# A change to a kernel

A Trainium2 kernel in raw Bass. Each change is traced through the code before it is run; then its result is given, and at the end why.

## The inputs

From the reference program:

~~~python
D_MODEL = 2048
BATCH = 1
SEQ = 256
DEPTH = 1
DEC_BATCH = 8
DEC_SEQ = 4
PAST_LEN = 1024
PAGE_SIZE = 128
HEAD_DIM = 128
N_MIX_HEADS = D_MODEL // HEAD_DIM
MEM_HEADS = 4
FOX_HEADS = (N_MIX_HEADS - MEM_HEADS) // 2
HGRN_HEADS = N_MIX_HEADS - MEM_HEADS - FOX_HEADS
FOX_W = FOX_HEADS * HEAD_DIM
HGRN_W = HGRN_HEADS * HEAD_DIM
MEM_W = MEM_HEADS * HEAD_DIM
MIX_W = FOX_W + HGRN_W + MEM_W
IN_W = 3 * FOX_W + FOX_HEADS + 4 * HGRN_W + MEM_W
MEM_TOKENS = 256
Q_BLOCK = 128
HGRN_CHUNK = 64
N_GROUPS = 4
EXPERTS_PER_GROUP = 8
N_EXPERTS = N_GROUPS * EXPERTS_PER_GROUP
EXPERT_FF = D_MODEL // 4
TOP_K = 2
MOE_BLOCK = 128
EPS = 1e-6
FOX_FORGET_BIAS = 2.0
kernel_name = 'hymba_fox_hgrn2_hier_moe_step'
~~~

The reference program's inputs, by name, type and shape:

~~~text
x_prompt: float32 [1, 256, 2048]
x_sample: float32 [8, 4, 2048]
cache_fox_k: float32 [1, 80, 128, 6, 128]
cache_fox_v: float32 [1, 80, 128, 6, 128]
cache_fox_logf: float32 [1, 80, 128, 6]
cache_mem_k: float32 [1, 8, 256, 4, 128]
cache_mem_v: float32 [1, 8, 256, 4, 128]
state_hgrn: float32 [1, 8, 6, 128, 128]
page_table: int32 [8, 8]
mem_prompt: float32 [1, 256, 2048]
g_attn_norm: float32 [1, 2048]
w_in: float32 [1, 2048, 5894]
b_fox_f: float32 [1, 6]
g_fox_q: float32 [1, 128]
g_fox_k: float32 [1, 128]
lb_logits: float32 [2, 768]
g_hgrn_out: float32 [1, 128]
g_mem_norm: float32 [1, 2048]
w_mem_kv: float32 [1, 2048, 1024]
g_mem_q: float32 [1, 128]
g_mem_k: float32 [1, 128]
w_out: float32 [1, 2048, 2048]
g_ffn_norm: float32 [1, 2048]
w_router_group: float32 [1, 2048, 4]
b_router_group: float32 [1, 4]
w_router_expert: float32 [1, 2048, 32]
b_router_expert: float32 [1, 32]
w_gate_e: float32 [1, 32, 2048, 512]
w_up_e: float32 [1, 32, 2048, 512]
w_down_e: float32 [1, 32, 512, 2048]
~~~

## The kernel

This version passes the check below. Parts that the changes do not touch are left out, as marked.

~~~python
from contextlib import ExitStack
import concourse.bass as bass
from concourse import mybir
D = 2048
P = 128
KC = D // P
SEQ = 256
NB, NL = 8, 4
NS = NB * NL
T = SEQ + NS
TILES = [(0, P), (P, P), (SEQ, NS)]
MEM = 256
HF, HG, HM = 6, 6, 4
FW, MW = HF * P, HM * P
IN_W = 7 * FW + HF + MW
FF_COL = 3 * FW
NPG, PG = 8, 128
HB = 4 * HF
POOL = 80
PAST = NPG * PG
# ... lines 21 to 29 left out
HQ, HFG, HI, HGT, FQ, FK, FV, MQ = 0, 6, 12, 18, 24, 30, 36, 42
NBLK = 46
NN = HF + HF + HM + HM + HG
# ... lines 33 to 36 left out
FRONT = 4480
# ... lines 38 to 40 left out
def build(nc, x_prompt, x_sample, cache_fox_k, cache_fox_v, cache_fox_logf, cache_mem_k, cache_mem_v,
# ... lines 42 to 48 left out
    ds = bass.ds
    x_tok_d = [x_prompt[0, 0:P, :], x_prompt[0, P:SEQ, :], x_sample.rearrange("b l d -> (b l) d")]
    mem_tok_d = [mem_prompt[0, 0:P, :], mem_prompt[0, P:MEM, :]]
    w_in_d = w_in[0].rearrange("(k p) n -> p k n", p=P)
    w_kv_d = w_mem_kv[0].rearrange("(k p) n -> p k n", p=P)
    w_out_d = w_out[0].rearrange("(k p) n -> p k n", p=P)
# ... lines 55 to 63 left out
    k_pages = cache_fox_k[0].rearrange("g t h d -> g t (h d)")
    v_pages = cache_fox_v[0].rearrange("g t h d -> g t (h d)")
    ctx = ExitStack()
    with ctx:
# ... lines 68 to 96 left out
        def view(off, *dims):
            n = 1
            for d in dims:
                n *= d
            a = arena[:, off:off + n]
            if len(dims) == 2:
                return a.rearrange("p (a b) -> p a b", b=dims[1])
            if len(dims) == 3:
                return a.rearrange("p (a b c) -> p a b c", b=dims[1], c=dims[2])
            return a
        RAW = 0
        CAT = RAW + NBLK * T
        MRAW = CAT + KC * T
        MTOK = MRAW + 8 * MEM
        TOK = MTOK + 2 * 1024
        WORK = TOK + 9 * FW
        raw = view(RAW, NBLK, T)
# ... lines 114 to 117 left out
        cat = view(CAT, KC, T)
# ... lines 119 to 135 left out
        front = sb("front", [P, FRONT])
# ... lines 137 to 149 left out
        vpar = view(TOK, 2, 2, FW)
        vsam = view(TOK + 4 * FW, FW)[0:NS]
        states = view(TOK + 5 * FW, NCH, P)
        vmask = [view(TOK + 5 * FW + NCH * P + n * 4 * P, 4, P) for n in range(2)]
        ff_strips = view(TOK + 5 * FW + NCH * P, T)
        s_in = [view(MTOK + n * NB * P, NB, P) for n in range(2)]
        ktil = in_front(P, 3, P)
        parity = sb("parity", [P, 2])
# ... lines 158 to 164 stand in the diff
        decay_b = front[0:4 * HB, 1536:1536 + 2 * (PAST // 4 + NS)].rearrange("p (t n) -> p t n", t=2)
        q_diag = front[:, 2320:2320 + FW]
        sum_row = front[:, 4240:4240 + P]
# ... lines 168 to 181 stand in the diff
        mkeysT = view(MRAW + 4 * MW, HM, MEM)
# ... lines 183 to 190 stand in the diff
        HSC = TOK + 3 * D
        UNIT5 = HSC + 3 * D
        YT = UNIT5 + UNIT
        FREE = YT + KC * T
        PICKS = YT + KC * P + UNIT
        UNIT_AT = (UNIT, 2 * UNIT, UNIT5, 0, 3 * UNIT, 4 * UNIT)
        whole = [view(o, UNIT) for o in UNIT_AT] + [front[:, 0:UNIT]]
# ... lines 198 to 261 left out
        WO_K = [k for k in range(KC) if not 6 <= k < 12]
# ... lines 263 to 267 left out
        q_fox = sb("q_fox", [P, HF * 32])
        pair_sum = sb("pair_sum", [P, 8, NL])
        q_mem = sb("q_mem", [P, HM, 32])
# ... lines 271 to 276 left out
        ptab_row = sb("ptab_row", [1, NB * NPG], i32)
# ... lines 278 to 293 left out
        PS = ctx.enter_context(nc.psum_tensor("PS", [P, 8, 512], f32))
# ... lines 295 to 307 left out
        w_in_slot = [sem(f"w_in_slot{n}") for n in range(2)]
        wff_in = sem("wff_in")
        blk_filled = sem("blk_filled")
        blk_drained = sem("blk_drained")
# ... lines 312 to 316 left out
        hn_done = sem("hn_done")
        tk_filled = sem("tk_filled")
        tk_drained = sem("tk_drained")
        lf_act = sem("lf_act")
# ... lines 321 to 333 left out
        out_done = sem("out_done")
        wo_in = [sem(f"wo_in{n}") for n in range(3)]
        x_again = sem("x_again")
        wo_filled = sem("wo_filled")
# ... lines 338 to 407 left out
        gate_done = sem("gate_done")
# ... lines 409 to 411 left out
        pa_scored = sem("pa_scored")
# ... lines 413 to 416 left out
        pa_tc = sem("pa_tc")
        pa_pv = sem("pa_pv")
        pa_out = sem("pa_out")
        ptrow_in = sem("ptrow_in")
        k_in = tok_in + [sem(f"k_in{n}") for n in range(5, NPG)]
        mk_loaded = sem("mk_loaded")
        v_loaded = sem("v_loaded")
        kt_filled = sem("kt_filled")
        kt_act = sem("kt_act")
        kt_dve = sem("kt_dve")
        q_clear = sem("q_clear")
        q_set = sem("q_set")
        d_scored = sem("d_scored")
# ... lines 430 to 441 left out
        d_pv = sem("d_pv")
# ... lines 443 to 463 left out
        def by_token_fills(dst, b0):
            return [(dst[0:n, t, h0 * P:(h0 + m) * P], n, [raw[:, b0 + h, t0:t0 + n] for h in range(h0, h0 + m)])
# ... lines 466 to 471 left out
        TOKF = memory_fills(4) + memory_fills(0) + by_token_fills(ktok, FK)[0:2] + values_fills() + by_token_fills(ktok, FK)[2:6]
        NTF = len(TOKF)
        TOKB = [6, 7] * 6 + [7] * 4
        KU = 2
# ... lines 476 to 481 stand in the diff
        ORDER = [3, 4, 5, 0, 1, 2]
        LAST = [FK + h for h in range(HF)] + [FV + h for h in range(HF)] + [MQ + h for h in range(HM)] + [HGT + h for h in range(HG)]
        NLAST = len(LAST)
        LAST0 = 8 + 4 * 6
        NFILL = LAST0 + NLAST
        STEP_AT = [(12, 14)] + [(n, k) for n in range(13, 18) for k in (4, 11)] + \
                  [(n, k) for n in range(18, 21) for k in (2, 7, 12)] + [(21, 4), (21, 11)]
        assert len(STEP_AT) == NU + 2
        block = ctx.enter_context(nc.Block())
        @block.sync
        def _(sp):
# ... lines 493 to 500 left out
            for k, landed in ((0, kv_first_in), (KC // 2, w_in_slot[0])):
                sp.dma_start(wslot[0][:, k:k + KC // 2, :], w_kv_d[:, k:k + KC // 2, 0:384]).then_inc(landed, 16)
            for n in range(3):
                sp.dma_start(NORM[2 + n][0][0:NORM[2 + n][1]], x_tok_d[n]).then_inc(tok_in[2 + n], 16)
            sp.dma_start(wslot[1], w_kv_d[:, :, 384:768]).then_inc(w_in_slot[1], 16)
            sp.dma_start(g_ffn_r[:, :].rearrange("p (q k) -> p q k", q=2), g_ffn_norm[0].rearrange("(q p k) -> p q k", q=2, p=P)).then_inc(wff_in, 16)
            sp.dma_start(b_f[:, :], b_fox_f.rearrange("a h -> h a")).then_inc(wff_in, 16)
            sp.dma_start(w_ff, w_in_d[:, :, FF_COL:FF_COL + HF]).then_inc(wff_in, 16)
            sp.wait_ge(blk_filled, 3)
            sp.dma_start(wslot[0][:, :, 0:256], w_kv_d[:, :, 768:1024]).then_inc(w_in_slot[0], 16)
            hg0 = FF_COL + HF
            with sp.Fori(0, 3) as g:
                sp.wait_ge(blk_filled, g * 6 + 6)
                sp.dma_start(wslot[1][:, :, 0:2 * P], w_in_d[:, :, ds(g * 2 * P + hg0, 2 * P)]).then_inc(w_in_slot[1], 16)
                sp.dma_start(wslot[1][:, :, 2 * P:3 * P], w_in_d[:, :, ds(g * 2 * P + (hg0 + FW), P)]).then_inc(w_in_slot[1], 16)
                sp.wait_ge(blk_filled, g * 6 + 8)
                sp.dma_start(wslot[0][:, :, 0:P], w_in_d[:, :, ds(g * 2 * P + (hg0 + FW + P), P)]).then_inc(w_in_slot[0], 16)
                sp.dma_start(wslot[0][:, :, P:3 * P], w_in_d[:, :, ds(g * 2 * P + (hg0 + 2 * FW), 2 * P)]).then_inc(w_in_slot[0], 16)
            for half in (1, 0):
                sp.wait_ge(blk_filled, 26 - 2 * half)
                for k in (0, KC // 2):
                    sp.dma_start(wslot[half][:, k:k + KC // 2, :], w_in_d[:, k:k + KC // 2, 384 * (1 - half):384 * (2 - half)]).then_inc(w_in_slot[half], 16)
            for i in range(2):
                for half in (1, 0):
                    sp.wait_ge(blk_filled, 6 * i + 32 - 3 * half)
                    col = (i + 1) * FW + 384 * (1 - half)
                    sp.dma_start(wslot[half], w_in_d[:, :, col:col + 384]).then_inc(w_in_slot[half], 16)
            mq0, gt0 = IN_W - MW, IN_W - MW - FW
            sp.wait_ge(blk_filled, 41)
            sp.dma_start(wslot[1], w_in_d[:, :, mq0:mq0 + 384]).then_inc(w_in_slot[1], 16)
            sp.wait_ge(blk_filled, 44)
            sp.dma_start(wslot[0][:, :, 0:P], w_in_d[:, :, mq0 + 384:mq0 + 512]).then_inc(w_in_slot[0], 16)
            sp.dma_start(wslot[0][:, :, P:3 * P], w_in_d[:, :, gt0:gt0 + 2 * P]).then_inc(w_in_slot[0], 16)
            sp.wait_ge(blk_filled, 47)
            sp.dma_start(wslot[1], w_in_d[:, :, gt0 + 2 * P:gt0 + 5 * P]).then_inc(w_in_slot[1], 16)
            no = 0
            sp.wait_ge(tk_drained, NTF)
            for dst_p, dst_s, src in ((fox_k_p, fox_k_s, ktok), (fox_v_p, fox_v_s, vtok)):
                sp.dma_start(dst_p[0, 0].rearrange("(a t) h d -> t a (h d)", t=P), src[:, 0:2, :]).then_inc(out_done, 16)
                sp.dma_start(dst_s[0].rearrange("b l h d -> (b l) (h d)"), src[0:NS, 2, :] if src is ktok else vnew[0:NS, :]).then_inc(out_done, 16)
                no += 2
            for dst, c in ((mem_k_p, 0), (mem_v_p, 512)):
                sp.dma_start(dst[0, 0].rearrange("(a t) h d -> t a (h d)", t=P), mtok[:, :, c:c + 512]).then_inc(out_done, 16)
                no += 1
            sp.wait_ge(lft_drained, 1)
            sp.dma_start(fox_logf_p[0, 0].rearrange("(a t) h -> t a h", t=P), lftok[:, 0:2, :]).then_inc(out_done, 16)
            sp.dma_start(fox_logf_s[0].rearrange("b l h -> (b l) h"), lftok[0:NS, 2, :]).then_inc(out_done, 16)
            no += 2
            sp.dma_start(ptab_row[:, :], page_table.rearrange("(a b) g -> a (b g)", a=1)).then_inc(ptrow_in, 16)
            sp.wait_ge(ptrow_in, 16)
            def load_key_page(b, g, first=False):
                page = sp.value_load(ptab_row[0:1, ds(b * NPG + g, 1)], min_val=0, max_val=POOL - 1)
                if not first:
                    sp.wait_ge(kt_dve, NPG * (b - 1) + g + 1)
                sp.dma_start(kpage[g], k_pages[ds(page, 1)].rearrange("g t n -> t (g n)")).then_inc(k_in[g], 16)
            def load_mem_keys(b, first=False):
                if not first:
                    sp.wait_ge(kt_filled, b * KU)
                sp.dma_start(mk_in, cache_mem_k[0][ds(b, 1)].rearrange("b (a t) h d -> t (b a) (h d)", t=P)).then_inc(mk_loaded, 16)
            sp.wait_ge(decay_set, 1 + NPG)
            for t in range(2):
                old = decay[HB * t:HB * (t + 1), 0:PAST].rearrange("p (g a k) -> p a g k", a=4, k=32)
# ... lines 563 to 597 stand in the diff
                    load_key_page(b, g)
                    if g == 3:
                        load_mem_keys(b)
                if b in (4, 6):
                    sp.wait_ge(fill_done, b - 2)
                    load_wo_hgrn(b // 2)
# ... lines 604 to 612 stand in the diff
                sp.dma_start(group_unit(g, x).rearrange("p (k n) -> p k n", n=src.shape[4]),
                             src[ds(p * XQ + x, 1), g % 2].rearrange("e p k n -> p (e k) n")).then_inc(group_in[g % 3], 16)
            def load_last_unit(x):
                sp.dma_start(group_unit(GROUPS - 1, x)[:, 0:D], w_down_q[(QUADS - 1) * XQ + x, 2]).then_inc(group_in[2], 16)
            def load_last_columns():
                for c in range(4):
                    cols = slice(c * 512, (c + 1) * 512)
                    for x in range(XQ):
                        sp.dma_start(group_unit(GROUPS - 1, x)[:, D + c * 512:D + (c + 1) * 512],
# ... lines 622 to 635 left out
                    load_last_columns()
            def load_first(g, x):
                sp.dma_start(group_unit(g, x).rearrange("p (k n) -> p k n", n=FFW), w_gate_r[x, g]).then_inc(group_in[g % 3], 16)
            load_first(0, 2)
# ... lines 640 to 649 stand in the diff
            sp.wait_ge(wo_filled, NWO)
            for x in (0, 2):
                load_first(1, x)
            sp.wait_ge(lg_filled, NWO)
# ... lines 654 to 673 left out
            def expert_loads(e, first=False):
                for c in range(2):
# ... lines 676 to 678 left out
                    for q in range(2):
                        sp.dma_start(wg_u[c][:, 8 * q:8 * q + 8, :],
                                     w_gate_r[ds(e, 1), q, :, :, cols].rearrange("e p k n -> p (e k) n")).then_inc(unit_in[2 * c], 16)
                    if not first:
                        sp.wait_ge(mu_filled, e * 4 + (2 * c - 2))
                    for q in range(2):
                        sp.dma_start(wu_u[c][:, 8 * q:8 * q + 8, :],
                                     w_up_r[ds(e, 1), q, :, :, cols].rearrange("e p k n -> p (e k) n")).then_inc(unit_in[2 * c + 1], 16)
                for c in range(2):
# ... lines 688 to 690 left out
                    sp.dma_start(wd_u[c], w_down_d[ds(e, 1), :, :, cols].rearrange("e p k n -> p (e k) n")).then_inc(unit_in[4 + c], 16)
# ... lines 692 to 705 left out
        def _(pool):
# ... lines 707 to 767 left out
            for h in range(HG):
                for c in range(2):
                    if h:
                        pool.wait_ge(ds_filled, 3 * (h - 1) + 2 + c)
                    pool.tensor_tensor(vmask[c][0:NS], vsam[:, h * P:(h + 1) * P].rearrange("p (a v) -> p a v", a=1).to_broadcast([NS, 4, P]),
                                       batch_of[:, 4 * c:4 * c + 4].rearrange("p (b a) -> p b a", a=1).to_broadcast([NS, 4, P]),
                                       ALU.mult).then_inc(sm_set, 1)
                if h:
                    states_out(h - 1)
            states_out(HG - 1)
            pool.wait_ge(stp_out, 16 * HG)
# ... lines 779 to 805 stand in the diff
                    pool.dma_start(b_rt[:, NG:NG + NE], b_router_expert).then_inc(rt_in, 16)
                    pool.dma_start(w_rt_in[:, :, 0:NG], w_rg_d).then_inc(rt_in, 16)
                    pool.dma_start(w_rt_in[:, :, NG:NG + NE], w_re_d).then_inc(rt_in, 16)
            pool.wait_ge(wo_filled, 9)
            pool.memset(h_scaled[:, 2, :], 0.0).then_inc(consts_set, 1)
        @block.scalar
        def _(act):
# ... lines 813 to 815 left out
            for n, (src, m, c) in enumerate(NORM):
# ... lines 817 to 821 left out
                act.activation(rstd[0:m, c:c + 1], ssq[0:m, c:c + 1], ACT.Sqrt, bias=eps_t[0:m, :], scale=1.0 / D).then_inc(sqrt_done, 1)
                if n == 1:
                    act.wait_ge(mem1_rcp, 1)
                    act.activation(src, src, ACT.Copy, scale=rstd[:, c:c + 1]).then_inc(scaled, 1)
            act.wait_ge(lb_diff, 1)
            act.activation(lbw[:, 2:4, :], lbw[:, 0:2, :], ACT.Exp).then_inc(lb_exp, 1)
            for j in range(8):
                act.wait_ge(blk_filled, j + 1)
                act.activation(mraw[:, j, :], PS[:, j, 0:MEM], ACT.Copy).then_inc(blk_drained, 1)
            for n, j in enumerate(ORDER):
                act.wait_ge(blk_filled, 8 + n + 1)
                act.activation(raw[:, 6 * (n // 2) + n % 2, :], PS[:, j, 0:T], ACT.Copy).then_inc(blk_drained, 1)
            def group_prep(g, hq, hf, hi):
                act.wait_ge(blk_drained, g * 6 + 14)
# ... lines 836 to 839 left out
                act.activation(gV, hi, ACT.Copy).then_inc(hg_prep, 1)
            with act.Fori(0, 2) as g:
                group_prep(g, raw[:, ds(g * 2 + HQ, 2), :], raw[:, ds(g * 2 + HFG, 2), :], raw[:, ds(g * 2 + HI, 2), :])
                for n, j in enumerate(ORDER):
                    act.wait_ge(blk_filled, g * 6 + (14 + n + 1))
                    act.activation(raw[:, ds(g * 2 + (6 * (n // 2) + n % 2 + 2), 1), :], PS[:, j:j + 1, 0:T], ACT.Copy).then_inc(blk_drained, 1)
            group_prep(2, raw[:, HQ + 4:HQ + 6, :], raw[:, HFG + 4:HFG + 6, :], raw[:, HI + 4:HI + 6, :])
            for n, j in enumerate(ORDER):
                act.wait_ge(blk_filled, 26 + n + 1)
                act.activation(raw[:, FQ + n, :], PS[:, j, 0:T], ACT.Copy).then_inc(blk_drained, 1)
            def block_out(n):
                act.wait_ge(blk_filled, LAST0 + n + 1)
                act.activation(raw[:, LAST[n], :], PS[:, n % 2, 0:T], ACT.Copy).then_inc(blk_drained, 1)
# ... lines 853 to 894 left out
            def unit_step(s):
                if s < NU:
                    act.wait_ge(pa_max, s + 1)
                    if s >= 2:
                        act.wait_ge(pa_t, s - 1)
                    act.activation(probs[:, s % 2, 0:width(s)], PS[:, 2 + s % 2, 0:width(s)], ACT.Exp, bias=nmax[:, s % 2:s % 2 + 1],
                                   accum_out=psum_p[:, s % 2:s % 2 + 1]).then_inc(pa_exp, 1)
                if s >= 2:
                    fox, h, qb = UNITS[s - 2]
                    act.wait_ge(pa_pv, s - 1)
                    act.activation(cat[:, h if fox else 12 + h, qb * P:(qb + 1) * P], PS[:, 5, 0:P], ACT.Copy).then_inc(pa_out, 1)
# ... lines 906 to 920 left out
            act.wait_ge(lf_act, 1)
            act.activation(ffw[:, :], ffw[:, :], ACT.Exp, scale=-1.0).then_inc(lf_act, 1)
            act.wait_ge(lf_act, 2)
            act.activation(ffw[:, :], ffw[:, :], ACT.Ln, bias=one_t[0:HF, :]).then_inc(lf_act, 1)
# ... lines 925 to 927 left out
            act.activation(negc[:, :], PS[0:HF, 7, 0:SEQ], ACT.Copy, scale=-1.0).then_inc(negc_set, 1)
            act.wait_ge(stp_out, 16 * HG)
            for n in range(2):
                act.wait_ge(sts_out[n], 16 * HG // 2)
# ... lines 932 to 938 left out
            act.activation(after_page[:, :], PS[0:NB * HF, 4, NS:NS + NPG], ACT.Copy).then_inc(decay_set, 1)
# ... lines 940 to 950 left out
            act.wait_ge(o_added, HG)
# ... lines 952 to 961 left out
            unit_step(3)
            tokens_out(15)
            unit_step(4)
            block_out(14)
            unit_step(5)
            unit_step(6)
            block_out(15)
            act.wait_ge(blk_drained, LAST0 + 16)
            act.wait_ge(hn_sum, 5)
            for n in SUMS[6]:
# ... lines 972 to 982 stand in the diff
                block_out(n)
            unit_step(20)
            unit_step(21)
            block_out(21)
            act.wait_ge(blk_drained, NFILL)
            act.activation(raw[:, HGT:HGT + HG, :], raw[:, HGT:HGT + HG, :], ACT.Silu).then_inc(sig_done, 1)
            def mem_keys_out(b, i):
                act.wait_ge(kt_filled, b * KU + (i + 1))
                act.activation(mkeysT[:, 2 * i:2 * i + 2, :], PS[:, i, :].rearrange("p (h t) -> p h t", h=2), ACT.Copy).then_inc(kt_act, 1)
# ... lines 992 to 997 left out
            def probs_out(b):
# ... lines 999 to 1002 left out
                act.activation(dprobT[:, 3:5, :], PS[:, 5, 0:MEM].rearrange("p (a r) -> p a r", r=P), ACT.Copy).then_inc(d_tc, 1)
            def outputs_out(b):
                act.wait_ge(d_pv, b + 1)
                if b:
                    act.wait_ge(d_ot, b)
                act.activation(dout, PS[:, 6:8, :].rearrange("p a b -> p (a b)")[:, 0:FW + P], ACT.Copy).then_inc(d_oc, 1)
            act.wait_ge(out_done, 16 * N_ROWS_OUT)
            for i in range(KU):
                mem_keys_out(0, i)
            for b in range(NB):
                act.wait_ge(d_scored, b + 1)
# ... lines 1014 to 1021 left out
            for m, (n, t) in enumerate(WO_TILES):
# ... lines 1023 to 1026 left out
                act.activation(hT_blk[m % 2][:, 0:4 * w], PS[:, 5 + m % 2, 0:4 * w], ACT.Copy).then_inc(ht_drained, 1)
# ... lines 1028 to 1032 left out
            act.activation(rstd[:, 5:8], ssq[:, 5:8], ACT.Sqrt, bias=eps_t[:, :], scale=1.0 / D).then_inc(h_rstd, 1)
# ... lines 1034 to 1066 left out
        def _(dve):
            steps = [0]
            def step(ins):
                steps[0] += 1
                ins.then_inc(dve_step, 1)
                dve.wait_ge(dve_step, steps[0])
# ... lines 1073 to 1136 left out
            with dve.Fori(0, 3) as g:
# ... lines 1138 to 1176 left out
                for j in range(NL):
                    o = gO if j == 0 else gTmp
                    ins = dve.tensor_tensor(sa(o)[:, :, :, j:NL], spacked(PS[:, 6, :], j), sa(gV)[:, :, :, 0:NL - j], ALU.mult)
# ... lines 1180 to 1212 left out
            for h in range(HG):
# ... lines 1214 to 1220 left out
                for n in range(1, NCH):
                    ins = dve.scalar_tensor_tensor(out=states[:, n, :], in0=states[:, n - 1, :], scalar=decays[:, h, n:n + 1],
# ... lines 1223 to 1239 left out
            def heads_scaled(q):
                dve.wait_ge(hn_rows, q + 1)
                for a, n in enumerate(SPREAD[q]):
                    src, w, g = NORMS[n]
                    dve.scalar_tensor_tensor(out=src, in0=src, scalar=gq[:, g:g + 1], in1=PS[:, (2 if q < 4 else 6) + a, 0:w],
                                             op0=ALU.mult, op1=ALU.mult).then_inc(hn_done, 1)
            def unit_step(s):
                if 1 <= s <= NU:
                    u = s - 1
                    dve.wait_ge(pa_t, u + 1)
                    if u >= 2:
                        dve.wait_ge(pa_pv, u - 1)
                    dve.tensor_copy(probsT[:, u % 2, 0:width(u) // P, :],
                                    PS[:, 4, 0:width(u)].rearrange("p (a q) -> p a q", q=P)).then_inc(pa_tc, 1)
                if s < NU:
                    fox, h, qb = UNITS[s]
                    dve.wait_ge(pa_scored, s + 1)
                    if s >= 2:
                        dve.wait_ge(pa_exp, s - 1)
                    if fox:
                        o = PS[:, 2 + s % 2, qb * P:(qb + 1) * P]
                        step(dve.tensor_tensor(o, o, causal[:, :], ALU.add))
                    dve.tensor_reduce(nmax[:, s % 2:s % 2 + 1], PS[:, 2 + s % 2, 0:width(s)], AX.X, ALU.max, negate=True).then_inc(pa_max, 1)
                    dve.wait_ge(pa_exp, s + 1)
                    step(dve.reciprocal(psum_p[:, s % 2:s % 2 + 1], psum_p[:, s % 2:s % 2 + 1]))
                    dve.tensor_scalar(probs[:, s % 2, 0:width(s)], probs[:, s % 2, 0:width(s)], psum_p[:, s % 2:s % 2 + 1], None,
                                      ALU.mult).then_inc(pa_prob, 1)
            reciprocals(0)
            heads_scaled(0)
            dve.wait_ge(lf_act, 3)
# ... lines 1270 to 1275 left out
            dve.tensor_tensor(lfm[:, :, :], lftok[0:NS, 2:3, :].to_broadcast([NS, NB, HF]),
                              batch_of[:, :].rearrange("p (b a) -> p b a", a=1).to_broadcast([NS, NB, HF]),
                              ALU.mult).then_inc(lfm_done, 1)
            for q in (1, 2, 3):
                heads_scaled(q)
            for s in range(8):
                unit_step(s)
            reciprocals(1)
            unit_step(8)
            heads_scaled(4)
# ... lines 1286 to 1323 stand in the diff
                if b == 0:
                    dve.wait_ge(x_again, 48 + DECAY_IN)
                dve.wait_ge(fill_done, b + 1)
                if t:
# ... lines 1328 to 1331 left out
            def page_out(b, g):
                dve.wait_ge(k_in[g], b * 16 + (32 if g < 6 else 16))
                dve.transpose(keysB[:, :, g, :], kpage[g].rearrange("p (n d) -> p n d", d=32)).then_inc(kt_dve, 1)
            def decode_max(b):
                dve.wait_ge(d_scored, b + 1)
# ... lines 1337 to 1353 left out
            def decode_sums(b):
# ... lines 1355 to 1359 left out
                step(dve.reciprocal(inv[:, 1:2], psum_p[:, 3:4]))
                dve.tensor_scalar(mix[:, 0:HF, :].rearrange("p h t -> p (h t)"), strip_sum[:, 0:HF * NL], inv[:, 0:1], None, ALU.mult)
                dve.tensor_scalar(mix[:, HF:HF + HM, :], ident[:, :].rearrange("p (j c) -> p j c", c=32)[:, :, 0:NL],
                                  inv[:, 1:2], None, ALU.mult).then_inc(d_rcp, 1)
            def heads_out(b):
                dve.wait_ge(d_ot, b + 1)
                o = slice(SEQ + b * NL, SEQ + (b + 1) * NL)
# ... lines 1367 to 1380 stand in the diff
                        page_out(b, g)
            for b in range(NB):
                decode_max(b)
                if b + 1 < NB:
# ... lines 1385 to 1403 left out
            dve.tensor_tensor(w_rt, w_rt_in, G_FFN.rearrange("p (k a) -> p k a", a=1).to_broadcast([P, KC, NG + NE]), ALU.mult).then_inc(gate_done, 1)
            dve.wait_ge(bias_filled, 1)
            dve.tensor_copy(b_all, PS[:, 2, 64:64 + NG + NE])
            for m, (n, t) in enumerate(WO_TILES):
                dve.wait_ge(wo_filled, m + 1)
                if t < 2:
                    o = h_tok[:, t, n * 512:(n + 1) * 512]
                    ins = dve.tensor_tensor(o, o, PS[:, t, :], ALU.add)
                else:
                    for j in range(4):
                        o = h_tok[0:NS, 2, n * 512 + j * P:n * 512 + (j + 1) * P]
                        ins = dve.tensor_tensor(o, o, PS[32 * j:32 * j + 32, 3, n * P:(n + 1) * P], ALU.add)
# ... lines 1416 to 1422 left out
            for t, (t0, w) in enumerate(TILES):
                ins = dve.scalar_tensor_tensor(out=logits[0:w, t, :], in0=logits_ps[t][0:w],
# ... lines 1425 to 1468 left out
            for t, (t0, w) in enumerate(TILES):
                ins = dve.tensor_tensor(slot_of[0:w, t, :], chosen[0:w, t, :], PS[0:w, 5, t * NE:(t + 1) * NE], ALU.mult)
            ins.then_inc(slots_set, 1)
            dve.wait_ge(slots_set, 1)
            def gate_values():
# ... lines 1474 to 1481 left out
                for t, (t0, w) in enumerate(TILES):
                    ins = dve.tensor_tensor(gates[0:w, t, :], c1g[0:w, t, :], rw[0:w, t, 0:NE], ALU.add)
                ins.then_inc(gates_set, 1)
                dve.wait_ge(gates_set, 1)
            def pick_pair(p):
                for t in range(3):
                    ins = dve.tensor_tensor(pick_tok[:, t, :, :], iota1.rearrange("p (a s) -> p a s", a=1).to_broadcast([P, XQ, SLOTS]),
# ... lines 1489 to 1497 left out
            def pair_dve(p, first=False, last=False):
# ... lines 1499 to 1501 left out
                for t in range(3):
                    ins = dve.tensor_tensor(pick_gate[:, t, :, :], pick_tok[:, t, :, :],
# ... lines 1504 to 1564 left out
        def _(pe):
# ... lines 1566 to 1755 left out
            def unit_step(s):
                if s < NU:
                    fox, h, qb = UNITS[s]
                    if s == 0:
                        pe.wait_ge(decay_set, 1 + NPG)
                    if s == 2 * HF:
                        pe.wait_ge(hn_done, NA + HM)
                    if s >= 2:
                        pe.wait_ge(pa_exp, s - 1)
                    o = PS[:, 2 + s % 2, 0:width(s)]
                    q = raw[:, (FQ if fox else MQ) + h, qb * P:(qb + 1) * P]
                    k = raw[:, FK + h, 0:width(s)] if fox else mraw[:, h, :]
                    last = pe.matmul(o, q, k, start=True, stop=not fox)
                    if fox:
                        last = pe.matmul(o, ident[0:HF, h:h + 1].to_broadcast([HF, P]), negc[:, 0:width(s)], start=False, stop=True)
                    last.then_inc(pa_scored, 1)
                if 1 <= s <= NU:
                    u = s - 1
                    pe.wait_ge(pa_prob, u + 1)
                    if u:
                        pe.wait_ge(pa_tc, u)
                    for a in range(width(u) // P):
                        last = pe.transpose(PS[:, 4, a * P:(a + 1) * P], probs[:, u % 2, a * P:(a + 1) * P], ident[:, :])
                    last.then_inc(pa_t, 1)
                if s >= 2:
                    u = s - 2
                    fox, h, qb = UNITS[u]
                    pe.wait_ge(pa_tc, u + 1)
                    if u == 0:
                        pe.wait_ge(tk_drained, 12)
                    else:
                        pe.wait_ge(pa_out, u)
                    na = width(u) // P
                    for a in range(na):
                        v = vtok[:, a, h * P:(h + 1) * P] if fox else mtok[:, a, MW + h * P:MW + (h + 1) * P]
                        last = pe.matmul(PS[:, 5, 0:P], v, probsT[:, u % 2, a, :], start=(a == 0), stop=(a == na - 1))
                    last.then_inc(pa_pv, 1)
# ... lines 1793 to 1848 left out
            def last_block(n):
# ... lines 1850 to 1856 left out
                pe.wait_ge(blk_drained, LAST0 + max(n - 1, 0))
                slot = 1 - n // 3 % 2
                if n % 3 == 0:
                    loads = (160, 176, 176, 192, 192, 224, 208, 240)[n // 3]
                    pe.wait_ge(w_in_slot[slot], loads)
# ... lines 1862 to 1872 stand in the diff
                    h = 2 * i + a // 2
                    last = pe.transpose(PS[:, i, a * P:(a + 1) * P], mk_in[:, a % 2, h * P:(h + 1) * P], ident[:, :])
                last.then_inc(kt_filled, 1)
# ... lines 1876 to 1882 stand in the diff
                    pe.wait_ge(d_tc, b * 2)
                    pe.wait_ge(d_rcp, b)
                t, n = divmod(b, 4)
                for s in range(3):
# ... lines 1887 to 1892 stand in the diff
                            pe.matmul(PS[strip(s), 4, 0:256], q_diag[:, 32 * m - 16 * e:32 * m - 16 * e + 32],
                                      keysB[:, m, :, :].rearrange("p g k -> p (g k)"), start=False, stop=False)
# ... lines 1895 to 1905 stand in the diff
            def max_row(b):
                pe.wait_ge(d_max, 3 * b + 2)
                pe.transpose(PS[0:1, 5, 256:384], part_max[:, :], ident[:, :]).then_inc(d_row, 1)
            def max_spread(b):
# ... lines 1910 to 1912 left out
            def probs_in(b):
                pe.wait_ge(d_exp, b + 1)
                pe.matmul(PS[:, 4, 385:386], sum_row, psum_p[:, 2:3], start=True, stop=True)
# ... lines 1916 to 1921 left out
            def decode_values(b):
# ... lines 1923 to 1939 left out
                last.then_inc(d_pv, 1)
            def decode_heads(b):
# ... lines 1942 to 1945 left out
                pe.matmul(PS[:, 7, 384 + NL * HF:384 + NL * (HF + HM)], dout[:, FW:FW + P],
                          mix[:, HF:HF + HM, :].rearrange("p h t -> p (h t)"), start=True, stop=True).then_inc(d_ot, 1)
            def hgrn_prompt(b, k):
# ... lines 1949 to 1953 left out
                last = pe.matmul(PS[:, 2, :], cat[:, 6 + k, t * P:(t + 1) * P], wo_hgrn[n % 2][:, k, :], start=(k == 0), stop=(k == HG - 1))
                if k == HG - 1:
                    last.then_inc(fill_done, 1)
            def hgrn_sample(b, k):
                n = b // 2
                for j in range(4):
                    pe.matmul(PS[strip(j), 3, n * P:(n + 1) * P], cat[:, 6 + k, SEQ:T], wo_hgrn[n % 2][:, k, j * P:(j + 1) * P],
                              start=(k == 0), stop=(k == HG - 1))
            WO_IN = [(wo_in[2], 32), (wo_in[0], 64), (wo_in[1], 64), (wo_in[2], 64)]
            def rest_prompt(n, t, ks):
                for k in ks:
                    if t == 0 and k == 0:
# ... lines 1966 to 1972 stand in the diff
            def rest_sample(n):
                pe.wait_ge(*WO_IN[n])
                if n:
# ... lines 1976 to 1982 stand in the diff
                n, t = WO_TILES[m]
                w = TILES[t][1]
                pe.wait_ge(h_added, m + 1)
                if m >= 2:
# ... lines 1987 to 1990 left out
            def tile_logits(m):
                n, t = WO_TILES[m]
                w = TILES[t][1]
                pe.wait_ge(ht_drained, m + 1)
                if m == 0:
                    pe.wait_ge(gate_done, 3)
                for c in range(4):
# ... lines 1998 to 2006 stand in the diff
                more = b + 1 < NB
                hgrn_prompt(b, 0)
                max_row(b)
                hgrn_prompt(b, 1)
# ... lines 2011 to 2206 left out
N_ROWS_OUT = 8
# ... lines 2208 to 2229 left out
~~~

## The check

Each version is built for the chip and then run in the instruction-level simulator with its race detector on. The run must end, and the outputs must be finite and agree with the reference within bounds. A version can fail by a data race, a semaphore race, a deadlock, NaN or inf, wrong values, a read of memory that it has not written, or a refusal by the build. The simulator fills memory that was never written with NaN and refuses most reads of bytes that still belong to an earlier tile. The race detector takes semaphore waits and drains, with what follows from them, as order. Queue order serves between TensorE's matmuls and transposes, except in the row-tile case below; on another engine it does not order a compute instruction's write after an earlier compute instruction's read, whatever the distance. It also counts as data races, when nothing orders them, two engines on one PSUM bank and 32-partition quadrant, reads included; two matmuls from different row tiles of one tiling mode into one bank and quadrant; and two Pool instructions in which different Q7 cores both read or both write the same 16 partitions, the cores being counted from each operand's start partition. A wait on an engine's compute instruction covers its earlier compute instructions. Most reads of SBUF or PSUM bytes last written under another tensor's name are refused, padding included.

## Change 1, to the kernel above

~~~diff
--- before.py
+++ after.py
@@ -158,7 +158,6 @@
         strip_sum = sb("strip_sum", [P, 32])
         probs = view(RAW, 2, SEQ)
         probsT = view(RAW + 2 * SEQ, 2, 2, P)
-        K_EARLY = 7
         DECAY_IN = 256
         kpage = [view(RAW + 1856 + g * FW, FW) for g in range(4)] + \
                 [front[:, 3376:3376 + FW], front[:, 0:FW], view(RAW + 11328, FW), front[:, FW:2 * FW]]
@@ -168,14 +167,18 @@
         q_rep = view(RAW + 1088, HF, 4, NS)
         w_rt_in = view(RAW + 512, KC, NG + NE)
         VRING = 12
-        vring = [view(WORK + s * FW, FW) for s in range(VRING)]
+        KEYS_AT = KC * T
+        KEYS_END = KEYS_AT + HF * PAST
+        vring = [view(WORK + o + s * FW, FW) for o in (KEYS_END, 0) for s in range(VRING // 2)]
         def vpage(b, g):
-            return vring[(NPG * b + g + 6) % VRING]
-        V_EARLY = 5
-        w_last = view(WORK + 8704, KC, P)
+            return vring[(NPG * b + g) % VRING]
+        V_EARLY = 6
+        w_last = view(TOK + D, KC, P)
         vnew = view(TOK + 8 * FW, FW)
-        qk_new = view(RAW, 16, NS)
-        keysB = view(WORK + 12 * FW, 4 * HF, NPG, 32)
+        q_new = front[:, 3088:3088 + HF * NS].rearrange("p (h t) -> p h t", t=NS)
+        k_new = view(RAW + 4928, HF, NS)
+        qm_new = view(RAW, HM, NS)
+        keysB = view(WORK + KEYS_AT, 4 * HF, NPG, 32)
         dprob = view(WORK + 12 * FW + HF * PAST, 256 + NS)
         mk_in = view(MRAW, 2, MW)
         mv_in = view(MRAW + 2 * MW, 2, MW)
@@ -183,8 +186,11 @@
         mprob = view(MRAW + 4 * MW + HM * MEM, MEM)
         dprobT = view(MTOK + 1280, 5, P)
         dout = view(RAW + MQ * T, FW + P)
-        wo_hgrn = [view(o, HG, 512) for o in (RAW + 5184, RAW + 8256)]
-        wo_rest = [view(o, HF + HM, 512) for o in (RAW + 1088, WORK + 9472, WORK, WORK + 9472)]
+        wo_hgrn = [view(o, HG, 512) for o in (RAW + 8256, RAW + 5184)]
+        wo_fox = [view(o, HF, 512) for o in (RAW + 8256, WORK + 9472, WORK, WORK + 9472)]
+        wo_mem = [view(o, HM, 512) for o in (RAW + 1856, WORK + 12544, WORK + 3072, WORK + 12544)]
+        def wo_row(n, k):
+            return wo_fox[n][:, k, :] if k < HF else wo_mem[n][:, k - HF, :]
         h_tok = view(TOK, 3, D)
         UNIT = 4096
         LATE, LATE_END = 5 * UNIT, TOK
@@ -476,6 +482,8 @@
         UNITS = [(True, h, qb) for h in range(HF) for qb in range(2)] + \
                 [(False, h, qb) for h in range(HM) for qb in range(2)]
         NU = len(UNITS)
+        NU_FOX = 2 * HF
+        PAGES0 = [0, 1, 2, 3, 7, 4, 5, 6]
         def width(u):
             fox, h, qb = UNITS[u]
             return (qb + 1) * P if fox else MEM
@@ -563,35 +571,45 @@
                 for a in range(4):
                     sp.dma_start(decay_b[HB * a:HB * (a + 1), t, 0:PAST // 4].rearrange("p (g k) -> p g k", k=32), old[:, a]).then_inc(x_again, 16)
                     sp.dma_start(decay_b[HB * a:HB * (a + 1), t, PAST // 4:], decay[HB * t:HB * (t + 1), PAST:KEYS]).then_inc(x_again, 16)
-            sp.wait_ge(blk_filled, 50)
-            sp.dma_start(w_last, w_in_d[:, :, gt0 + 5 * P:gt0 + 6 * P]).then_inc(w_in_slot[0], 16)
             def load_wo_hgrn(n):
                 sp.dma_start(wo_hgrn[n % 2], w_out_d[:, 6:12, n * 512:(n + 1) * 512]).then_inc(wo_in[n % 2], 16)
             def load_wo_rest(n, landed):
-                sp.dma_start(wo_rest[n][:, 0:HF, :], w_out_d[:, 0:HF, n * 512:(n + 1) * 512]).then_inc(landed, 16)
-                sp.dma_start(wo_rest[n][:, HF:HF + HM, :], w_out_d[:, 12:16, n * 512:(n + 1) * 512]).then_inc(landed, 16)
-            for g in range(K_EARLY):
-                if g == 4:
-                    sp.wait_ge(hn_done, NN)
-                load_key_page(0, g, True)
+                sp.dma_start(wo_fox[n], w_out_d[:, 0:HF, n * 512:(n + 1) * 512]).then_inc(landed, 16)
+                sp.dma_start(wo_mem[n], w_out_d[:, 12:16, n * 512:(n + 1) * 512]).then_inc(landed, 16)
             def load_tokens(t, n):
                 sp.dma_start(h_tok[0:n, t, :], x_tok_d[t]).then_inc(x_again, 16)
+            def load_next_key_page(n):
+                g = PAGES0[n]
+                page = sp.value_load(ptab_row[0:1, ds(NPG + g, 1)], min_val=0, max_val=POOL - 1)
+                sp.wait_ge(kt_dve, n + 1)
+                sp.dma_start(kpage[g], k_pages[ds(page, 1)].rearrange("g t n -> t (g n)")).then_inc(k_in[g], 16)
             assert no == N_ROWS_OUT
+            sp.wait_ge(blk_filled, 50)
+            for g in range(4):
+                load_key_page(0, g, True)
             sp.wait_ge(out_done, 16 * no)
+            sp.wait_ge(pa_out, NU_FOX)
+            sp.dma_start(w_last, w_in_d[:, :, gt0 + 5 * P:gt0 + 6 * P]).then_inc(w_in_slot[0], 16)
+            load_key_page(0, 7, True)
+            sp.wait_ge(lf_act, 4)
+            load_wo_hgrn(0)
             sp.wait_ge(x_again, DECAY_IN)
             load_tokens(0, P)
-            sp.wait_ge(pa_out, NU)
-            load_key_page(0, K_EARLY, True)
+            load_tokens(2, NS)
+            for n in range(3):
+                load_next_key_page(n)
+            sp.wait_ge(hn_done, NN)
+            for g in range(4, 7):
+                load_key_page(0, g, True)
+            load_next_key_page(3)
+            sp.wait_ge(pa_scored, NU)
             load_mem_keys(0, True)
+            for n in range(4, NPG):
+                load_next_key_page(n)
+            sp.wait_ge(blk_filled, NFILL)
             load_tokens(1, P)
-            load_tokens(2, NS)
+            load_mem_keys(1)
             sp.wait_ge(gate_done, 2)
-            load_wo_hgrn(0)
-            for g in range(4):
-                load_key_page(1, g)
-            load_mem_keys(1)
-            for g in range(4, NPG):
-                load_key_page(1, g)
             load_wo_hgrn(1)
             for b in range(2, NB):
                 for g in range(NPG):
@@ -604,9 +622,8 @@
             sp.wait_ge(kt_dve, NB * NPG)
             sp.wait_ge(fill_done, 6)
             load_wo_rest(0, wo_in[2])
-            sp.wait_ge(d_scored, NB)
+            sp.wait_ge(d_pv, NB)
             load_wo_rest(1, wo_in[0])
-            sp.wait_ge(d_pv, NB)
             load_wo_rest(2, wo_in[1])
             def load_unit(p, g, x):
                 src = (w_gate_r, w_up_r, w_down_r)[g // 2]
@@ -640,10 +657,10 @@
             load_first(1, 3)
             sp.wait_ge(d_ot, NB)
             sp.wait_ge(fill_done, NB)
+            load_first(0, 0)
+            sp.wait_ge(wo_filled, 3)
             load_first(0, 1)
-            sp.wait_ge(wo_filled, 3)
             sp.wait_ge(gate_done, 3)
-            load_first(0, 0)
             load_first(0, 3)
             sp.wait_ge(wo_filled, 6)
             load_wo_rest(3, wo_in[2])
@@ -779,27 +796,25 @@
             for n in range(2):
                 pool.wait_ge(sts_out[n], 16 * HG // 2)
             pool.wait_ge(ptrow_in, 16)
-            pool.wait_ge(blk_filled, 50)
             def load_values(b, g):
                 used = NPG * b + g - VRING
                 if used >= 0 and (g == 0 or used % NPG == 0):
                     pool.wait_ge(d_pv, used // NPG + 1)
                 if (b, g) == (0, V_EARLY):
                     pool.wait_ge(blk_filled, NFILL)
-                    pool.wait_ge(mk_loaded, 16)
                 page = pool.value_load(ptab_row[0:1, ds(b * NPG + g, 1)], min_val=0, max_val=POOL - 1)
                 pool.dma_start(vpage(b, g), v_pages[ds(page, 1)].rearrange("g t n -> t (g n)")).then_inc(v_in[b % 2], 16)
             def load_mem_values(b):
                 pool.dma_start(mv_in, cache_mem_v[0][ds(b, 1)].rearrange("b (a t) h d -> t (b a) (h d)", t=P)).then_inc(mv_loaded, 16)
+            pool.wait_ge(pa_scored, NU)
+            load_mem_values(0)
+            pool.wait_ge(blk_filled, NFILL - 1)
             for b in range(NB):
                 for g in range(NPG):
                     load_values(b, g)
                     if g == 3 and b:
                         pool.wait_ge(d_pv, b)
                         load_mem_values(b)
-                if b == 0:
-                    pool.wait_ge(pa_out, NU)
-                    load_mem_values(0)
                 if b == 1:
                     pool.wait_ge(gate_done, 1)
                     pool.dma_start(b_rt[:, 0:NG], b_router_group).then_inc(rt_in, 16)
@@ -972,11 +987,21 @@
                 square(n)
             unit_step(7)
             roots(1)
+            def queries_rep(c):
+                for a in range(4):
+                    act.activation(q_rep[32 * a:32 * a + 32, :, c, :], raw[32 * c:32 * c + 32, FQ:FQ + HF, SEQ:T], ACT.Copy)
             unit_step(8)
+            queries_rep(0)
             block_out(16)
             unit_step(9)
+            queries_rep(1)
             unit_step(10)
+            queries_rep(2)
             block_out(17)
+            queries_rep(3)
+            act.wait_ge(x_again, DECAY_IN)
+            act.activation(q_new, raw[:, FQ:FQ + HF, SEQ:T], ACT.Copy)
+            act.activation(k_new, raw[:, FK:FK + HF, SEQ:T], ACT.Copy).then_inc(lf_act, 1)
             for n in range(18, 21):
                 for i in range(3):
                     unit_step(3 * n - 43 + i)
@@ -1286,38 +1311,13 @@
             unit_step(9)
             heads_scaled(5)
             unit_step(10)
-            for q in (6, 7, 8):
-                unit_step(3 * q - 7)
-                heads_scaled(q)
-                unit_step(3 * q - 6)
-                unit_step(3 * q - 5)
-            unit_step(20)
-            unit_step(21)
-            dve.memset(q_fox[:, :], 0.0).then_inc(q_clear, 1)
-            dve.memset(q_mem[:, :, :], 0.0).then_inc(q_clear, 1)
-            dve.tensor_copy(sum_row.rearrange("p (a r) -> p a r", a=4),
-                            pair_sum[:, :, :].rearrange("p (a h) l -> p a (h l)", a=1).to_broadcast([P, 4, 32])).then_inc(q_clear, 1)
-            dve.wait_ge(x_again, DECAY_IN)
-            dve.memset(q_diag, 0.0).then_inc(q_clear, 1)
-            dve.wait_ge(hn_done, NN)
-            for c in range(4):
-                for a in range(4):
-                    dve.tensor_copy(q_rep[32 * a:32 * a + 32, :, c, :], raw[32 * c:32 * c + 32, FQ:FQ + HF, SEQ:T])
-            dve.wait_ge(pa_out, NU)
-            dve.memset(PS[96:P, 4, 0:256 + NS], 0.0)
-            dve.tensor_copy(qk_new[:, 0:2 * HF, :], raw[:, FQ:FQ + 2 * HF, SEQ:T])
-            dve.tensor_copy(qk_new[:, 2 * HF:2 * HF + HM, :], raw[:, MQ:MQ + HM, SEQ:T]).then_inc(gate_done, 1)
-            dve.wait_ge(out_done, 16 * N_ROWS_OUT)
-            dve.memset(dprobT[:, :, :], 0.0).then_inc(q_clear, 1)
-            dve.wait_ge(q_clear, 5)
-            dve.wait_ge(gate_done, 1)
             def queries(b):
                 q = slice(b * NL, (b + 1) * NL)
                 for a in range(4):
                     dve.tensor_copy(q_diag[32 * a:32 * a + 32].rearrange("p (n c) -> p n c", c=32)[:, :, NL * a:NL * a + NL],
                                     q_rep[32 * a:32 * a + 32, :, :, q].rearrange("p h c t -> p (h c) t"))
-                dve.tensor_copy(q_fox[:, :].rearrange("p (h c) -> p h c", c=32)[:, :, 0:NL], qk_new[:, 0:HF, q])
-                dve.tensor_copy(q_mem[:, :, 0:NL], qk_new[:, 2 * HF:2 * HF + HM, q]).then_inc(q_set, 1)
+                dve.tensor_copy(q_fox[:, :].rearrange("p (h c) -> p h c", c=32)[:, :, 0:NL], q_new[:, :, q])
+                dve.tensor_copy(q_mem[:, :, 0:NL], qm_new[:, :, q]).then_inc(q_set, 1)
             def filler_added(b):
                 n, t = divmod(b, 2)
                 o = h_tok[:, t, n * 512:(n + 1) * 512]
@@ -1367,14 +1367,46 @@
                 heads = PS[:, 7, 384:384 + (HF + HM) * NL].rearrange("p (h t) -> p h t", t=NL)
                 dve.tensor_copy(cat[:, 0:HF, o], heads[:, 0:HF, :])
                 dve.tensor_copy(cat[:, 12:16, o], heads[:, HF:HF + HM, :]).then_inc(d_out, 1)
+            dve.memset(q_fox[:, :], 0.0).then_inc(q_clear, 1)
+            dve.memset(q_mem[:, :, :], 0.0).then_inc(q_clear, 1)
+            dve.tensor_copy(sum_row.rearrange("p (a r) -> p a r", a=4),
+                            pair_sum[:, :, :].rearrange("p (a h) l -> p a (h l)", a=1).to_broadcast([P, 4, 32])).then_inc(q_clear, 1)
+            unit_step(11)
+            heads_scaled(6)
+            dve.wait_ge(x_again, DECAY_IN)
+            dve.memset(q_diag, 0.0).then_inc(q_clear, 1)
+            unit_step(12)
+            dve.wait_ge(blk_filled, 50)
+            unit_step(13)
+            page_out(0, 0)
+            unit_step(14)
+            heads_scaled(7)
+            page_out(0, 1)
+            unit_step(15)
+            page_out(0, 2)
+            unit_step(16)
+            page_out(0, 3)
+            unit_step(17)
+            heads_scaled(8)
+            page_out(0, 7)
+            unit_step(18)
+            unit_step(19)
+            page_out(0, 4)
+            page_out(0, 5)
+            unit_step(20)
+            page_out(0, 6)
+            dve.wait_ge(pa_tc, NU)
+            dve.memset(PS[96:P, 4, 0:256 + NS], 0.0)
+            step(dve.tensor_copy(qm_new, raw[:, MQ:MQ + HM, SEQ:T]))
+            dve.wait_ge(lf_act, 4)
+            dve.wait_ge(q_clear, 4)
             queries(0)
-            dve.wait_ge(blk_filled, NFILL)
-            for g in range(2):
-                page_out(0, g)
+            unit_step(21)
+            dve.wait_ge(pa_out, NU)
+            dve.memset(dprobT[:, :, :], 0.0).then_inc(gate_done, 1)
+            dve.wait_ge(gate_done, 1)
             dve.wait_ge(sig_done, 1)
             dve.tensor_tensor(cat[:, 6:6 + HG, :], cat[:, 6:6 + HG, :], raw[:, HGT:HGT + HG, :], ALU.mult).then_inc(gate_done, 1)
-            for g in range(2, NPG):
-                page_out(0, g)
             def pages_out(b, pages):
                 if b < NB:
                     for g in pages:
@@ -1862,11 +1894,12 @@
                 project(n % 2, T, xT, w_last if n == NLAST - 1 else wslot[slot], n % 3 * P, between=between)
             for n in range(NLAST):
                 last_block(n)
-            pe.wait_ge(blk_drained, NFILL)
             pe.wait_ge(hn_done, NN)
             pe.wait_ge(pa_out, NU)
             def mem_keys_in(b, i):
                 pe.wait_ge(mk_loaded, b * 16 + 16)
+                if b == 0:
+                    pe.wait_ge(blk_drained, NFILL)
                 if b:
                     pe.wait_ge(kt_act, b * KU + i - 1)
                 for a in range(4):
@@ -1876,7 +1909,6 @@
             def strip(j):
                 return slice(32 * j, 32 * j + 32)
             def decode_scores(b):
-                pe.wait_ge(kt_act, (b + 1) * KU)
                 pe.wait_ge(kt_dve, (b + 1) * NPG)
                 pe.wait_ge(q_set, b + 1)
                 if b:
@@ -1887,6 +1919,8 @@
                     pe.matmul(PS[strip(s), 4, 0:256 + NS], sel_rows[:, n, 2 * s:2 * s + 2, :, :].rearrange("p h a l -> p (h a l)"),
                               decay_b[:, t, :], start=True, stop=False)
                 for e in range(2):
+                    if b == 0:
+                        mem_keys_in(0, e)
                     for c in range(4):
                         for s in range(3):
                             m = 4 * (2 * s + e) + c
@@ -1895,11 +1929,12 @@
                 for e in range(2):
                     for s in range(3):
                         h = 2 * s + e
-                        pe.matmul(PS[strip(s), 4, 256:256 + NS], q_fox[:, 32 * h - 16 * e:32 * h - 16 * e + 32], qk_new[:, HF + h, :],
+                        pe.matmul(PS[strip(s), 4, 256:256 + NS], q_fox[:, 32 * h - 16 * e:32 * h - 16 * e + 32], k_new[:, h, :],
                                   start=False, stop=False)
                 for s in range(3):
                     pe.matmul(PS[strip(s), 4, 256:256 + NS], rep16[:, :, :].rearrange("p e r -> p (e r)"), causal16[:, b, :],
                               start=False, stop=True)
+                pe.wait_ge(kt_act, (b + 1) * KU)
                 for j in range(HM):
                     last = pe.matmul(PS[strip(j), 5, 0:MEM], q_mem[:, j, :], mkeysT[:, j, :], start=True, stop=True)
                 last.then_inc(d_scored, 1)
@@ -1966,7 +2001,7 @@
                         pe.wait_ge(*WO_IN[n])
                     if n and k == 0:
                         pe.wait_ge(h_added, WO_TILES.index((n - 1, t)) + 1)
-                    last = pe.matmul(PS[:, t, :], cat[:, WO_K[k], t * P:(t + 1) * P], wo_rest[n][:, k, :],
+                    last = pe.matmul(PS[:, t, :], cat[:, WO_K[k], t * P:(t + 1) * P], wo_row(n, k),
                                      start=(k == 0), stop=(k == HF + HM - 1))
                     if k == HF + HM - 1:
                         last.then_inc(wo_filled, 1)
@@ -1976,7 +2011,7 @@
                     pe.wait_ge(h_added, WO_TILES.index((n - 1, 2)) + 1)
                 for k in range(HF + HM):
                     for j in range(4):
-                        last = pe.matmul(PS[strip(j), 3, n * P:(n + 1) * P], cat[:, WO_K[k], SEQ:T], wo_rest[n][:, k, j * P:(j + 1) * P],
+                        last = pe.matmul(PS[strip(j), 3, n * P:(n + 1) * P], cat[:, WO_K[k], SEQ:T], wo_row(n, k)[:, j * P:(j + 1) * P],
                                          start=(k == 0), stop=(k == HF + HM - 1))
                 last.then_inc(wo_filled, 1)
             def tile_transposed(m):
@@ -1998,9 +2033,6 @@
                     last = pe.matmul(logits_ps[t][0:w], hT_blk[m % 2][:, c * w:(c + 1) * w], w_rt[:, 4 * n + c, :],
                                      start=(n == 0 and c == 0), stop=(n == 3 and c == 3))
                 last.then_inc(lg_filled, 1)
-            pe.wait_ge(blk_drained, NFILL)
-            for i in range(KU):
-                mem_keys_in(0, i)
             decode_scores(0)
             pe.wait_ge(gate_done, 2)
             for b in range(NB):
~~~

### Trace

1. Hunks in order.
   - `K_EARLY` goes.
   - `vring`, `vpage`, `V_EARLY`, `w_last`, `keysB`, `wo_hgrn` and `wo_rest` move. `qk_new` splits into `q_new`, `k_new`, `qm_new`.
   - `NU_FOX` and `PAGES0` appear.
   - SP: key pages, tokens, `w_last`, `wo_hgrn(0)` and mem keys are reordered. The gates for `load_wo_rest(1)` and `load_first(0, 0/1)` change.
   - Pool: value pages wait for `blk_filled` 53, mem values for `pa_scored` 20.
   - ACT: writes `q_rep`, `q_new`, `k_new` and raises `lf_act` to 4.
   - DVE: clears and pages are interleaved with units, and `gate_done` 1 moves to the `dprobT` memset.
   - PE: `mem_keys_in(0, e)` moves inside `decode_scores(0)`, and the `kt_act` wait comes later.

2. Bases in words: T=288, CAT=13248, MRAW=17856, MTOK=19904, TOK=21952, WORK=28864. Value slots 0..5 are WORK+10752..15360 and slots 6..11 are WORK+0..4608. `keysB` is WORK+4608..10752. `dprob` starts at 9216+6144=15360. These four do not overlap.

3. Which projection data lies under them? The addresses of `xT` and `wslot` are left out. The sizes (4608, 6144, 6144) suggest WORK+0, +4608 and +10752. With `slot = 1 - n//3 % 2`, blocks 15..17 read slot 0 and 18..20 read slot 1. DVE waits `blk_filled, 50` (block 17 done) before `page_out(0, 0)`. Pool waits `NFILL - 1` = 53 (block 20 done) before slots 0..5, and 54 before page 6 goes over `xT`. Each gate matches its region.

4. `w_last` is TOK+2048..4096, in key/value row space. SP first waits `out_done` 128 and `pa_out, NU_FOX` = 12, so the fox value matmuls have read `vtok`. `load_tokens(1, P)` overwrites exactly these words after `blk_filled, NFILL`, which is block 21's last read. Tokens 0 and 2 take +0..2048 and +4096..6144, and `vnew` starts at +6144.

5. Can `w_last` deadlock? Block 21 needs it. `pa_out` 12 comes from ACT's `unit_step(13)`. `STEP_AT` puts unit 13 in block 18, which of the drains needs only 49, `block_out(16)`. ACT's new wait on `x_again` 256 follows `block_out(17)`, and SP issues those 16 DMAs before any new gate. The chain moves forward.

6. DVE pages. Pages 0..3 load after `blk_filled` 50. Page 7 follows `w_last`. Pages 4..6 need `hn_done` 26, raised by `heads_scaled(8)` before page 7 is consumed. SP's three next-batch loads before that need `kt_dve` 1..3, given by pages 0..2 before `heads_scaled(8)`. DVE consumes in the order 0,1,2,3,7,4,5,6, and `kt_dve >= n+1` with `PAGES0[n]` names that same page. Batch 2, page g waits 8+g+1. No page is overwritten early.

7. Key counts: `page_out(0, g)` wants 32 below g=6 and 16 above. The three sems from `range(5, NPG)` make `k_in[5]` new, so it needs an earlier 16. `kv_first_in`, whose definition is left out, may be that source. The change does not alter this sum.

8. Does ACT read finished queries? 26 norms over `SPREAD`, with banks 2.. for q<4 and 6.. after, fit 4×4+5×2. That puts FQ, FK and mem keys in q 0..3. ACT's `unit_step(8)` waits `pa_max` 9, which DVE raises after `heads_scaled(3)`. `SPREAD` itself is unprinted, but unit 0 onward reads those heads.

9. Destinations: `q_rep` is RAW+1088..1856, past `probsT` (ends 1024) and before key page 0 at 1856. `k_new` is 4928..5120, between page 3 and HGT at 5184. `q_new` is front 3088..3280, between `q_diag` and page 4 at 3376. `qm_new` is RAW 0..128 in `probs` slot 0. Unit 19 uses slot 1, and DVE waits `pa_tc` 20 first, so slot 0 is finished.

10. Is `wo_hgrn(0)`, RAW+8256..11328, loaded over live data? It covers the FQ tail, FK and part of FV. SP has waited `tk_drained` NTF, `pa_out` 12 and `lf_act` 4. The last rides on the `k_new` copy and covers ACT's earlier query copies. `wo_hgrn(1)`, 5184..8256, waits `gate_done` 2, the product that last reads HGT. Visible `lf_act` increments reach 3 before, so 4 is unique as far as printed.

11. Removed DVE waits. `out_done` guarded `dprobT` (MTOK+1280) against the mem output DMAs. DVE now passes `page_out(0, 7)`, whose load SP issues after `out_done` 128, so order follows, with `pa_out` 20 for PE reads. `q_clear` has four increments and a wait of 4. `qm_new` is read after its `step`, closing the same-engine hazard that the Trainium skill's VectorE page says a DRAIN does not cover.

12. PSUM: the memset of partitions 96..127 in bank 4 follows `pa_tc` 20. PE's strips wait for `q_set` 1, later in DVE order. `mem_keys_in(0, 0/1)` writes banks 0 and 1 after `blk_drained` 54. The open bank 4 groups are untouched, since `first_mm` clears bits only in its own bank, as the Trainium skill states under PSUM. `kt_act` 2 is awaited before `mkeysT` is read. ACT reaches `mem_keys_out` after Silu without needing `d_scored`, so no cycle forms.

13. Mem inputs: `mk_in` replaces `mraw` 0..3 after `pa_scored` 20, the last scoring read. `mv_in` replaces `mraw` 4..7, already transposed. `load_mem_keys(1)` waits `kt_filled` 2, so `mk_loaded` 16 cannot be met by the wrong load.

14. Output weights: `wo_fox[0]` reuses `wo_hgrn[0]` after `fill_done` 6. `wo_mem[0]` is RAW+1856..3904, after `kt_dve` 64. Sets 1 and 2 overlap keys and values and wait `d_pv` 8. The group unit map is left out. By `UNIT_AT`, unit 0 (4096..8192) misses both parts of set 0, while unit 1 (8192..12288) waits `wo_filled` 3 and unit 3 waits `gate_done` 3. `load_first(0, 2)` at WORK+5376..9472 fits between sets 2 and 1.

15. Earlier uses of `front`: page 7 at 768..1536 now loads before `hn_done` 26, and `q_diag`, `q_new` and `sum_row` are written sooner. The tenants of `front` during the norms are left out, so no conflict can be shown.

16. Weighing: no printed line gives a race, cycle, wrong count or unwritten read. The riskiest printed access is the `dprobT` memset without its old wait, closed by `load_key_page(0, 7, True)` after `sp.wait_ge(out_done, 16 * no)`. The residual risk is a data race in `front`. The forecast is a pass.

Verdict before the run: it passes the check (chance of passing: 75 in 100).

### Result

The version passed the check. It also gave the right result on a Trainium2 chip.

## Why change 1 passed

A near version failed with a data race:

~~~text
RaceCondition: Single-core race (core 0)
WRITE(PS) without proper synchronization with prior op READ(PS) which is DVE instruction #648, but this WRITE is only synchronized with DVE instructions through #645.
Prior Instruction I-4372 : DVE TensorCopy wait:S[pa_pv]>=18 out=[dt.float32@arena_set+768:[[45888, 128], [1, 256]]] in=[dt.float32@PS_set+2048:[[4096, 128], [1, 256]]]  update:S[pa_tc]++1
Current Instruction I-4375 : DVE Memset out=[dt.float32@PS_set+395264:[[4096, 32], [1, 288]]] mode=Const constant=0 
~~~

From that version to this one:

~~~diff
--- before.py
+++ after.py
@@ -1396,4 +1396,5 @@
             unit_step(20)
             page_out(0, 6)
+            dve.wait_ge(pa_tc, NU)
             dve.memset(PS[96:P, 4, 0:256 + NS], 0.0)
             step(dve.tensor_copy(qm_new, raw[:, MQ:MQ + HM, SEQ:T]))
~~~

The easiest place to break is bank 4. In `unit_step(20)` the Vector engine copies unit 19's transposed probabilities out of `PS[:, 4, 0:width(u)]`. Soon afterwards it runs `dve.memset(PS[96:P, 4, 0:256 + NS], 0.0)`. Both touch partitions 96..127, columns 0..255.

The old kernel had `dve.wait_ge(pa_out, NU)` before this memset. That covered the copy indirectly: PE's value matmuls for unit 19 wait for `pa_tc` 20, and ACT's `pa_out` 20 waits for `pa_pv` 20. The change moves the memset ahead of `unit_step(21)` and of that wait. `dve.wait_ge(pa_tc, NU)` replaces the order, since the copy itself makes the 20th `pa_tc` increment.

The near version lacks only this line. Its message names the pair: a TensorCopy with `S[pa_pv]>=18` reading `PS_set+2048` (bank 4), which is unit 19, and a Memset at `PS_set+395264`, which is 96 × 4096 + 2048. The deciding rule is the checker's: on an engine other than TensorE, queue order does not order a compute instruction's write after an earlier compute instruction's read. The message confirms it. The near version on a chip was not run. VectorE's queue is described as strict FIFO, so harm there is unlikely; this is inferred, since a next op that is not held may start before the pipe empties.

The trace in hindsight. The forecast was right. Step 12 decided the bank 4 question: "follows `pa_tc` 20". It did not say that the reader is the Vector engine's own copy, nor that queue order would not do. Step 16 ranked the `dprobT` memset as riskiest, while the near run shows the bank 4 memset to be the access that broke. Step 3 (places of `xT` and `wslot`), step 7 (the earlier 16 on `k_in[5]`), step 8 (`SPREAD`), step 14 (the group unit map) and step 15 (`front` tenants) rested on left-out lines or a guess. The pass settles for the simulator that no race, hang or wrong value arises from them. It does not show which hidden line supplies the 16.

To carry over. When a Vector memset or write to PSUM is moved ahead of a wait that came back through other engines, check whether that wait also ordered the engine's own earlier read of the same bytes. If it did, look for a semaphore wait on that read, because the race detector does not accept queue order there.
